# A change to a kernel

A Trainium2 kernel in Tile for eight cores. Each change is traced through the code before it is run; then its result is given, and at the end why.

## The reference

~~~python
import math
import jax, jax.numpy as jnp
from jax import lax
import numpy as np
D_MODEL = 2048
BATCH = 1
SEQ = 1024
DEPTH = 1
HEAD_DIM = 64
N_Q_HEADS = D_MODEL // 128
N_KV_HEADS = 4
Q_PER_KV = N_Q_HEADS // N_KV_HEADS
ATTN_W = N_Q_HEADS * HEAD_DIM
KV_W = N_KV_HEADS * HEAD_DIM
WINDOW = 128
BLOCK = 128
SSM_W = D_MODEL // 2
GROUP = 16
N_GROUPS = SSM_W // GROUP
STATE = 64
IN_SIZES = (ATTN_W, KV_W, KV_W, ATTN_W, SSM_W, SSM_W, D_MODEL, D_MODEL)
IN_W = sum(IN_SIZES)
NORM_EPS = 1e-6
kernel_name = "hybrid_swa_sink_s5_gated_merge"
def rms_norm(x, w):
    xf = x.astype(jnp.float32)
    y = xf * lax.rsqrt(jnp.mean(xf * xf, axis=-1, keepdims=True) + NORM_EPS)
    return (y * w.astype(jnp.float32)).astype(x.dtype)
def sliding_window_attention(q, k, v, sinks):
    b, l = q.shape[0], q.shape[1]
    nb = l // BLOCK
    qb = q.reshape(b, nb, BLOCK, N_KV_HEADS, Q_PER_KV, HEAD_DIM)
    kb = k.reshape(b, nb, BLOCK, N_KV_HEADS, HEAD_DIM)
    vb = v.reshape(b, nb, BLOCK, N_KV_HEADS, HEAD_DIM)
    k_prev = jnp.concatenate([jnp.zeros_like(kb[:, :1]), kb[:, :-1]], axis=1)
    v_prev = jnp.concatenate([jnp.zeros_like(vb[:, :1]), vb[:, :-1]], axis=1)
    kk = jnp.concatenate([k_prev, kb], axis=2)
    vv = jnp.concatenate([v_prev, vb], axis=2)
    scale = 1.0 / math.sqrt(HEAD_DIM)
    scores = jnp.einsum('bnqgrd,bnsgd->bngrqs', qb, kk).astype(jnp.float32) * scale
    q_loc = jnp.arange(BLOCK)[:, None] + BLOCK
    k_loc = jnp.arange(2 * BLOCK)[None, :]
    diff = q_loc - k_loc
    k_abs = (jnp.arange(nb)[:, None, None] - 1) * BLOCK + k_loc[None]
    valid = (diff >= 0)[None] & (diff < WINDOW)[None] & (k_abs >= 0)
    scores = jnp.where(valid[None, :, None, None], scores, -1e30)
    sink = jnp.broadcast_to(
        sinks.astype(jnp.float32).reshape(1, 1, N_KV_HEADS, Q_PER_KV, 1, 1),
        scores.shape[:-1] + (1,))
    probs = jax.nn.softmax(jnp.concatenate([scores, sink], axis=-1), axis=-1)[..., :-1]
    out = jnp.einsum('bngrqs,bnsgd->bnqgrd', probs.astype(v.dtype), vv)
    return out.reshape(b, l, ATTN_W)
def s5_ssm(u, A_re, A_im, log_dt, B_re, B_im, C_re, C_im, D_skip):
    dt = jnp.exp(log_dt)[:, None]
    mag = jnp.exp(dt * A_re)
    ab_re = mag * jnp.cos(dt * A_im)
    ab_im = mag * jnp.sin(dt * A_im)
    num_re = ab_re - 1.0
    num_im = ab_im
    den = A_re * A_re + A_im * A_im
    cf_re = (num_re * A_re + num_im * A_im) / den
    cf_im = (num_im * A_re - num_re * A_im) / den
    bu_re = jnp.einsum('blgh,gph->blgp', u, B_re)
    bu_im = jnp.einsum('blgh,gph->blgp', u, B_im)
    b_re = cf_re * bu_re - cf_im * bu_im
    b_im = cf_re * bu_im + cf_im * bu_re
    a_re = jnp.broadcast_to(ab_re, b_re.shape)
    a_im = jnp.broadcast_to(ab_im, b_im.shape)
    def combine(e1, e2):
        a1r, a1i, b1r, b1i = e1
        a2r, a2i, b2r, b2i = e2
        return (a2r * a1r - a2i * a1i,
                a2r * a1i + a2i * a1r,
                a2r * b1r - a2i * b1i + b2r,
                a2r * b1i + a2i * b1r + b2i)
    _, _, s_re, s_im = lax.associative_scan(combine, (a_re, a_im, b_re, b_im), axis=1)
    y = (jnp.einsum('blgp,ghp->blgh', s_re, C_re)
         - jnp.einsum('blgp,ghp->blgh', s_im, C_im)
         + D_skip * u)
    return y
def setup_float32(seed: int = 0) -> dict:
    key = jax.random.key(0)
    ks = jax.random.split(key, 20)
    f32 = jnp.float32
    n = jnp.arange(STATE, dtype=f32)
    x = jax.random.normal(ks[0], (BATCH, SEQ, D_MODEL), f32)
    norm_w = 1.0 + 0.02 * jax.random.normal(ks[1], (D_MODEL,), f32)
    w_in = jax.random.normal(ks[2], (D_MODEL, IN_W), f32) * D_MODEL ** -0.5
    q_norm_w = 1.0 + 0.02 * jax.random.normal(ks[3], (HEAD_DIM,), f32)
    k_norm_w = 1.0 + 0.02 * jax.random.normal(ks[4], (HEAD_DIM,), f32)
    sinks = jax.random.normal(ks[5], (N_Q_HEADS,), f32)
    w_attn_proj = jax.random.normal(ks[6], (ATTN_W, D_MODEL), f32) * ATTN_W ** -0.5
    A_re = -0.5 + 0.01 * jax.random.normal(ks[7], (N_GROUPS, STATE), f32)
    A_im = math.pi * n[None, :] + 0.01 * jax.random.normal(ks[8], (N_GROUPS, STATE), f32)
    log_dt = jax.random.uniform(ks[9], (N_GROUPS,), f32, math.log(1e-3), math.log(1e-1))
    b_scale = (2.0 * GROUP) ** -0.5
    B_re = jax.random.normal(ks[10], (N_GROUPS, STATE, GROUP), f32) * b_scale
    B_im = jax.random.normal(ks[11], (N_GROUPS, STATE, GROUP), f32) * b_scale
    c_scale = (2.0 * STATE) ** -0.5
    C_re = jax.random.normal(ks[12], (N_GROUPS, GROUP, STATE), f32) * c_scale
    C_im = jax.random.normal(ks[13], (N_GROUPS, GROUP, STATE), f32) * c_scale
    D_skip = jax.random.normal(ks[14], (N_GROUPS, GROUP), f32)
    w_glu = jax.random.normal(ks[15], (SSM_W, 2 * SSM_W), f32) * SSM_W ** -0.5
    b_glu = 0.01 * jax.random.normal(ks[16], (2 * SSM_W,), f32)
    w_ssm_proj = jax.random.normal(ks[17], (SSM_W, D_MODEL), f32) * SSM_W ** -0.5
    w_out = jax.random.normal(ks[18], (D_MODEL, D_MODEL), f32) * D_MODEL ** -0.5
    return {"x": x, "norm_w": norm_w, "w_in": w_in, "q_norm_w": q_norm_w,
            "k_norm_w": k_norm_w, "sinks": sinks, "w_attn_proj": w_attn_proj,
            "A_re": A_re, "A_im": A_im, "log_dt": log_dt, "B_re": B_re, "B_im": B_im,
            "C_re": C_re, "C_im": C_im, "D_skip": D_skip, "w_glu": w_glu,
            "b_glu": b_glu, "w_ssm_proj": w_ssm_proj, "w_out": w_out}
def reference_float32(x, norm_w, w_in, q_norm_w, k_norm_w, sinks, w_attn_proj, A_re, A_im,
              log_dt, B_re, B_im, C_re, C_im, D_skip, w_glu, b_glu, w_ssm_proj, w_out):
    b, l, _ = x.shape
    split_pts = list(np.cumsum(IN_SIZES)[:-1])
    f32 = jnp.float32
    for _layer in range(DEPTH):
        h = rms_norm(x, norm_w)
        proj = h @ w_in
        q, k, v, a_gate, u, z, g_a, g_s = jnp.split(proj, split_pts, axis=-1)
        q = rms_norm(q.reshape(b, l, N_Q_HEADS, HEAD_DIM), q_norm_w)
        k = rms_norm(k.reshape(b, l, N_KV_HEADS, HEAD_DIM), k_norm_w)
        v = v.reshape(b, l, N_KV_HEADS, HEAD_DIM)
        attn = sliding_window_attention(q, k, v, sinks)
        y_a = (attn * jax.nn.silu(a_gate)) @ w_attn_proj
        u_g = u.reshape(b, l, N_GROUPS, GROUP).astype(f32)
        y_ssm = s5_ssm(u_g, A_re.astype(f32), A_im.astype(f32), log_dt.astype(f32),
                       B_re.astype(f32), B_im.astype(f32), C_re.astype(f32),
                       C_im.astype(f32), D_skip.astype(f32))
        y_ssm = jax.nn.gelu(y_ssm.reshape(b, l, SSM_W)).astype(x.dtype)
        glu_a, glu_b = jnp.split(y_ssm @ w_glu + b_glu, 2, axis=-1)
        y_s = (glu_a * jax.nn.sigmoid(glu_b) * jax.nn.silu(z)) @ w_ssm_proj
        merged = jax.nn.sigmoid(g_a) * y_a + jax.nn.sigmoid(g_s) * y_s
        x = x + merged @ w_out
    return x
_drawn_inputs = setup_float32
def setup_float32(seed=0):
    import zlib
    import numpy as np
    out = dict(_drawn_inputs(seed))
    spreads = {}
    factors = {'norm_w': 8.0,
     'q_norm_w': 8.0,
     'k_norm_w': 8.0,
     'sinks': 120.986,
     'A_re': 64.0,
     'A_im': 64.0,
     'log_dt': 64.0,
     'B_re': 64.0,
     'B_im': 64.0,
     'C_re': 64.0,
     'C_im': 64.0,
     'b_glu': 56.206}
    for name, (base, spread) in spreads.items():
        noise = np.random.default_rng([zlib.crc32(name.encode()), seed]).standard_normal(out[name].shape)
        drawn = base * np.exp(spread * noise) if base else spread * noise
        out[name] = __import__('jax').numpy.asarray(drawn.astype(out[name].dtype))
    for name, factor in factors.items():
        out[name] = (out[name] * factor).astype(out[name].dtype)
    return out
def setup_inputs():
    return {k: jnp.asarray(v).astype(jnp.bfloat16) for k, v in setup_float32(0).items()}
def reference(**inputs):
    out = reference_float32(**{k: v.astype(jnp.float32) for k, v in inputs.items()})
    return jax.tree.map(lambda v: v.astype(jnp.bfloat16), out)
~~~

## The kernel

This version passes the check below. Parts that the changes do not touch are left out, as marked.

~~~python
import math
from concourse import mybir
import concourse.bass as bass
from concourse.replica_groups import PhysicalAddress, get_dma_mask_from_physical, logical_to_physical_core_id
BF = mybir.dt.bfloat16
F32 = mybir.dt.float32
AF = mybir.ActivationFunctionType
ALU = mybir.AluOpType
AX = mybir.AxisListType
MAGIC = 12582912.0
TURN = 6.283185
PIECES = [(0, 2), (2, 2), (4, 4), (8, 4), (12, 4)]
GROUPS = [list(range(8))]
SEGS = [(0, 256), (256, 256), (512, 200), (712, 184), (896, 128)]
def input_shard_spec():
    r = ("core_a", "core_b", "hbm")
    return {
        "x": (None, r, None),
        "A_re": (r, None), "A_im": (r, None), "log_dt": (r,),
        "B_re": (r, None, None), "B_im": (r, None, None),
        "C_re": (r, None, None), "C_im": (r, None, None),
        "D_skip": (r, None), "sinks": (r,),
        "w_attn_proj": (None, r), "w_ssm_proj": (None, r),
    }
def kernel(tc, ins, outs):
    nc = tc.nc
    V, A, G, T = nc.vector, nc.scalar, nc.gpsimd, nc.tensor
    out = outs[0].rearrange("o t d -> (o t) d")
    x = ins["x"].rearrange("o t d -> (o t) d")
    w_in = ins["w_in"].rearrange("(k p) n -> p k n", p=128)
    w_glu = ins["w_glu"].rearrange("(k p) n -> p k n", p=128)
    w_out = ins["w_out"].rearrange("(k p) n -> p k n", p=128)
    w_ap = ins["w_attn_proj"].rearrange("(k p) n -> p k n", p=128)
    w_sp = ins["w_ssm_proj"].rearrange("(k p) n -> p k n", p=128)
    def chip(arm):
        first = arm.logical - arm.logical % 8
        return arm.logical % 8, [logical_to_physical_core_id(first + r, arm.node_id_4, trn_type="TRN2") for r in range(8)]
    def engines(a, b):
        return bin(get_dma_mask_from_physical(a, b)).count("1")
    def after(dma, inst):
        tc.add_manual_dep(dma.ins, inst.ins.name, mybir.DependencyInfo(
            mybir.DependencyClass.Sync, mybir.DependencyReason.DATA), reason="load order")
    from contextlib import ExitStack
    with ExitStack() as st:
        st.enter_context(nc.allow_non_contiguous_dma(reason="small parameter loads"))
        st.enter_context(nc.allow_low_precision(reason="bf16 operands"))
        cst = st.enter_context(tc.sbuf_pool(name="cst", bufs=1))
# ... lines 48 to 50 left out
        def R(kb, shape, dt, name):
            return reg.tile(shape, dt, name=name, offset=int(kb * 1024))
        ps = st.enter_context(tc.psum_pool(name="ps", bufs=1))
        aux = ["aux0", "aux1", "aux2"]
        def bank(tag, shape=(128, 512), dt=F32):
            slot = tag
            if tag == "aux":
                slot = aux.pop(0)
                aux.append(slot)
            return ps.tile(list(shape), dt, name=tag, tag=slot, bufs={"mm": 2, "att": 3}.get(tag, 1))
        ET = mybir.EngineType
# ... lines 62 to 64 left out
        nw16 = cst.tile([16, 128], BF, name="nw16")
        for a, b in XP3:
            nc.sync.dma_start(out=xs[:, a:b], in_=x[:, a:b])
        nc.sync.dma_start(out=nw16[:], in_=ins["norm_w"].rearrange("(k p) -> k p", p=128))
        pid = nc.sync.partition_id()
        quad = pid // 2
        odd = pid % 2
        def load_w(name, off, kb, n=128):
            t = R(kb, [128, 16, n], BF, name)
            d = nc.sync.dma_start(out=t[:], in_=w_in[:, :, bass.ds(pid * n + off, n)])
            return t, d
        ldt = cst.tile([128, 8], BF, name="ldt")
        A.dma_start(out=ldt[:], in_=ins["log_dt"][:].unsqueeze(0).to_broadcast([128, 8]))
        pid_a = A.partition_id()
        wu = R(32, [128, 16, 128], BF, "wu")
        A.dma_start(out=wu[:, 0:12], in_=w_in[:, 0:12, bass.ds(pid_a * 128 + 2560, 128)])
        wqkv = R(36, [128, 16, 192], BF, "wqkv")
        nc.sync.dma_start(out=wqkv[:, 0:4, 0:128], in_=w_in[:, 0:4, bass.ds(pid * 128, 128)])
        cl = cst.tile([128, 2, 2, 64], BF, name="cl")
        for i, nm in enumerate(("C_re", "C_im")):
            nc.sync.dma_start(out=cl[:, i, 0], in_=ins[nm].rearrange("g h p -> (g h) p"))
        dsk8 = cst.tile([8, 16], BF, name="dsk8")
        nc.sync.dma_start(out=dsk8[:], in_=ins["D_skip"][:, :])
        bri = cst.tile([128, 2, 8, 16], BF, name="bri")
        nc.sync.dma_start(out=bri[64:128, 1], in_=ins["B_im"].rearrange("g p h -> p g h"))
        idf = cst.tile([128, 128], F32, name="idf")
        G.memset(idf[:], 1.0)
        G.affine_select(out=idf[:], in_=idf[:], pattern=[[-1, 128]], compare_op=ALU.is_equal, fill=0.0, base=0, channel_multiplier=1)
        a8 = cst.tile([8, 2, 64], BF, name="a8")
        G.dma_start(out=a8[:, 0], in_=ins["A_re"][:, :])
        G.dma_start(out=a8[:, 1], in_=ins["A_im"][:, :])
        idb = cst.tile([128, 128], BF, name="idb")
        hp = tc.manual_schedule(engines={ET.DVE, ET.PE, ET.Pool, ET.Activation})
        hp.__enter__()
        V.tensor_copy(idb[:], idf[:])
        def load_b(i, nm, hfs=(0, 1)):
            for hf in hfs:
                G.dma_start(out=bri[64 * hf:64 * hf + 64, i], in_=ins[nm].rearrange("g p h -> p g h"))
        mhalf = cst.tile([128, 8], F32, name="mhalf")
        V.memset(mhalf[:], -0.5)
        NT = 17
        ntab = cst.tile([128, NT], F32, name="ntab")
        G.iota(ntab[:, 0:9], pattern=[[1, 9]], base=0, channel_multiplier=0, allow_small_or_imprecise_dtypes=True)
        G.iota(ntab[:, 9:17], pattern=[[-1, 8]], base=7, channel_multiplier=0, allow_small_or_imprecise_dtypes=True)
        ctab = cst.tile([128, 128], F32, name="ctab")
        G.iota(ctab[:], pattern=[[1, 128]], base=0, channel_multiplier=0, allow_small_or_imprecise_dtypes=True)
        ph = cst.tile([128, 4], F32, name="ph")
        V.memset(ph[0:64, 0:1], 0.25)
        V.memset(ph[64:128, 0:1], 0.0)
        V.memset(ph[0:64, 1:2], 0.5)
        V.memset(ph[64:128, 1:2], 0.25)
        V.memset(ph[0:64, 2:3], 1.0)
        V.memset(ph[64:128, 2:3], -1.0)
        V.memset(ph[:, 3:4], 0.25 * TURN)
        ss = cst.tile([128, 4], F32, name="ss")
        rs = cst.tile([128, 1], F32, name="rs")
        dtb = cst.tile([128, 8], F32, name="dtb")
        r8 = cst.tile([8, 2, 2, 64], BF, name="r8")
        prm = cst.tile([128, 2, 8], F32, name="prm")
        ZT = cst.tile([128, 2, 8], F32, name="ZT")
        dg = cst.tile([128, 128], BF, name="dg")
        nwf = cst.tile([128, 16], F32, name="nwf")
        junk = R(88, [128, 2048], BF, "junk")
        hm = [R(160 + k0 / 4, [128, n, 128], BF, f"hm{k0}") for k0, n in PIECES]
        hT = [R(2 * k0, [128, 8, n, 128], BF, f"hT{k0}") for k0, n in PIECES]
        at = {k0 + i: (j, i) for j, (k0, n) in enumerate(PIECES) for i in range(n)}
        def H(k, r0, r1=None):
            j, i = at[k]
            return hT[j][:, r0, i] if r1 is None else hT[j][:, r0:r1, i]
        kT = R(124, [128, 8, 128], BF, "kT")
        vb = big.tile([128, 8, 64], BF, name="vb")
        xcm = tc.collective(replica_groups=GROUPS, shared_outs=[t[:] for t in hT] + [kT[:], vb[:]], sems=len(PIECES) + 2)
        xcc = xcm.__enter__()
        load_b(0, "B_re")
        load_b(1, "B_im", (0,))
        def square(e, i, a, b):
            if e is V:
                V.scalar_tensor_tensor(out=junk[:, a:b], in0=xs[:, a:b], scalar=1.0, in1=xs[:, a:b], op0=ALU.mult, op1=ALU.mult, accum_out=ss[:, i:i + 1])
            else:
                A.activation(out=junk[:, a:b], in_=xs[:, a:b], func=AF.Square, accum_out=ss[:, i:i + 1])
        square(V, 0, 0, 1024)
        square(A, 1, 1280, 1536)
        square(A, 2, 1536, 2048)
        V.scalar_tensor_tensor(out=ss[:, 0:1], in0=ss[:, 0:1], scalar=2048e-6, in1=ss[:, 1:2], op0=ALU.add, op1=ALU.add)
        square(V, 3, 1024, 1280)
        V.scalar_tensor_tensor(out=rs[:], in0=ss[:, 2:3], scalar=ss[:, 0:1], in1=ss[:, 3:4], op0=ALU.add, op1=ALU.add)
        G.tensor_tensor(out=rs[:], in0=rs[:], in1=mhalf[:, 0:1], op=ALU.pow)
        A.activation(out=dtb[:], in_=ldt[:], func=AF.Exp)
        V.tensor_copy(r8[:], a8[:].unsqueeze(2).to_broadcast([8, 2, 2, 64]))
        warm = bank("aux")
        for i in range(24):
            T.matmul(warm[:, 0:128], lhsT=idb[:], rhs=idb[:], start=True, stop=True)
        warm = bank("aux")
        for i in range(3):
            T.matmul(warm[:], lhsT=idb[:], rhs=xs[:, 0:512], start=True, stop=True)
        pp = bank("aux", [128, 2, 8], BF)
        for j in range(2):
            T.transpose(pp[:, j], r8[:, j].rearrange("p a d -> p (a d)"), idb[0:8, 0:8])
        pn = bank("aux", [128, 16], BF)
        T.transpose(pn[:], nw16[:], idb[0:16, 0:16])
        V.tensor_copy(prm[:], pp[:])
        V.tensor_scalar(dg[:], idf[:], rs[:, 0:1], math.sqrt(2048.0), ALU.mult, ALU.mult)
        V.tensor_tensor(out=ZT[:], in0=prm[:], in1=dtb[:].unsqueeze(1).to_broadcast([128, 2, 8]), op=ALU.mult)
        V.tensor_copy(nwf[:], pn[:])
        Z, TH = ZT[:, 0], ZT[:, 1]
        def frac(t, tmp):
            V.tensor_scalar(tmp, t, MAGIC, MAGIC, ALU.add, ALU.subtract)
            V.tensor_tensor(out=t, in0=t, in1=tmp, op=ALU.subtract)
        t88 = cst.tile([128, 8], F32, name="t88")
        thb = TH.unsqueeze(2).to_broadcast([128, 8, NT])
        ntb = ntab[:].unsqueeze(1).to_broadcast([128, 8, NT])
        NA = 16 * NT + 24
        ang = R(80, [128, NA], F32, "ang")
        angt = R(81.25, [128, NA], F32, "angt")
        sn = R(82.5, [128, NA], F32, "sn")
        nth = R(83.75, [128, 8, NT], F32, "nth")
        zn = R(84.5, [128, 8, NT], F32, "zn")
        tn = R(85.25, [128, 8, NT], F32, "tn")
        rc = R(86, [128, 8, NT], F32, "rc")
        mag = R(86.75, [128, 8, NT], F32, "mag")
        XYa = ang[:, 0:16 * NT].rearrange("p (x g n) -> p x g n", x=2, g=8)
        hp4 = []
        for j in range(4):
            p = bank(("att", "aux")[j % 2], [128, 4, 128])
            hp4.append(p)
            for i in range(4):
                k = 4 * j + i
                mx0 = T.matmul(p[:, i], lhsT=xs[:, 128 * k:128 * k + 128], rhs=dg[:], start=True, stop=True)
            if j == 2:
                V.tensor_scalar(TH, TH, 1.0 / (2 * math.pi), None, ALU.mult)
                frac(TH, t88[:])
                V.tensor_tensor(out=zn[:], in0=Z.unsqueeze(2).to_broadcast([128, 8, NT]), in1=ntb, op=ALU.mult)
                A.activation(out=tn[:], in_=zn[:], func=AF.Tanh, scale=0.5)
            for m, (k0, n) in enumerate(PIECES):
                if k0 // 4 != j:
                    continue
                if j % 2 == 0:
                    hm0 = V.tensor_tensor(out=hm[m][:], in0=p[:, k0 % 4:k0 % 4 + n], in1=nwf[:, k0:k0 + n].unsqueeze(2).to_broadcast([128, n, 128]), op=ALU.mult)
                else:
                    for i in range(n):
                        ev = A.activation(out=hm[m][:, i], in_=p[:, i], func=AF.Copy, scale=nwf[:, k0 + i:k0 + i + 1])
                        if j == 1 and i == 1:
                            after(nc.sync.dma_start(out=wqkv[:, 4:8, 0:128], in_=w_in[:, 4:8, bass.ds(pid * 128, 128)]), ev)
            if j == 1:
                after(nc.sync.dma_start(out=wu[:, 12:16], in_=w_in[:, 12:16, bass.ds(pid * 128 + 2560, 128)]), ev)
                after(nc.sync.dma_start(out=wqkv[:, 8:12, 0:128], in_=w_in[:, 8:12, bass.ds(pid * 128, 128)]), ev)
        dsin = cst.tile([128, 1], F32, name="dsin")
        A.activation(out=dsin[:], in_=ph[:, 1:2], func=AF.Sin)
        warm = bank("aux")
        for i in range(4):
            T.matmul(warm[:], lhsT=idb[:], rhs=xs[:, 0:512], start=True, stop=True)
        V.tensor_copy(cl[:, :, 1], cl[:, :, 0])
        d8 = cst.tile([8, 8, 16], BF, name="d8")
        V.tensor_copy(d8[:], dsk8[:].unsqueeze(1).to_broadcast([8, 8, 16]))
        V.tensor_tensor(out=nth[:], in0=thb, in1=ntb, op=ALU.mult)
        for i in range(2):
            V.tensor_scalar(XYa[:, i], nth[:], ph[:, i:i + 1], None, ALU.add)
        misc = ang[:, 16 * NT:].rearrange("p (a g) -> p a g", a=3)
        V.tensor_scalar(misc[:, 0], TH, 0.25, None, ALU.add)
        V.tensor_copy(misc[:, 1], TH)
        V.tensor_scalar(misc[:, 2], TH, 0.5, None, ALU.mult)
        frac(ang[:], angt[:])
        mask = cst.tile([128, 256], BF, name="mask")
        incs = []
        for j in range(len(PIECES)):
            incs.append(xcc.remote_dma_broadcast_einops(hT[j][:], hm[j][:], remote_sem=xcc.sems[j], repeat="R p k t -> S p R k t"))
        G.memset(mask[:], 0.0)
        G.affine_select(out=mask[:], in_=mask[:], pattern=[[-1, 256]], compare_op=ALU.is_ge, fill=-1e30, base=128, channel_multiplier=1)
        G.affine_select(out=mask[:], in_=mask[:], pattern=[[1, 256]], compare_op=ALU.is_gt, fill=-1e30, base=0, channel_multiplier=-1)
        V.tensor_scalar(rc[:], tn[:], -1.0, 1.0, ALU.mult, ALU.add)
        V.reciprocal(out=rc[:], in_=rc[:])
        psi = cst.tile([128, 8], F32, name="psi")
        V.tensor_scalar(psi[:], TH, 8.0, None, ALU.mult)
        frac(psi[:], t88[:])
        V.tensor_scalar(psi[:], psi[:], ph[:, 2:3], None, ALU.mult)
        V.scalar_tensor_tensor(out=mag[:], in0=tn[:], scalar=1.0, in1=rc[:], op0=ALU.add, op1=ALU.mult)
        xcc.wait_inc(xcc.sems[0], incs[0], acquire=[hT[0][:]])
        pu = [bank("mm") for _ in range(2)]
        def u_piece(k0, n):
            for hf in range(2):
                for k in range(k0, k0 + n):
                    m = T.matmul(pu[hf][:], lhsT=wu[:, k], rhs=H(k, 4 * hf, 4 * hf + 4), start=(k == 0), stop=(k == 15))
            return m
        gate = u_piece(*PIECES[0])
        pc = bank("aux", [128, 2, 128], BF)
        for i in range(2):
            T.transpose(pc[:, i], cl[:, i].rearrange("p a d -> p (a d)"), idb[:])
        pd = bank("aux", [128, 8], BF)
        T.transpose(pd[:], d8[:].rearrange("p t h -> p (t h)"), idb[0:8, 0:8])
        A.activation(out=sn[:], in_=ang[:], func=AF.Sin, scale=TURN)
        em1 = cst.tile([128, 8], F32, name="em1")
        V.scalar_tensor_tensor(out=em1[:], in0=tn[:, :, 1], scalar=2.0, in1=rc[:, :, 1], op0=ALU.mult, op1=ALU.mult)
        cri = R(94.25, [128, 2, 8, 16], F32, "cri")
        V.tensor_scalar(cri[:].rearrange("p i g h -> p (i g h)"), pc[:].rearrange("p i m -> p (i m)"), ph[:, 2:3], None, ALU.mult)
        dsk = cst.tile([128, 8], BF, name="dsk")
        V.tensor_copy(dsk[:], pd[:])
        sm = sn[:, 16 * NT:].rearrange("p (a g) -> p a g", a=3)
        XY = R(92, [128, 2, 8, NT], F32, "XY")
        V.tensor_tensor(out=XY[:], in0=sn[:, 0:16 * NT].rearrange("p (x g n) -> p x g n", x=2, g=8),
                        in1=mag[:].unsqueeze(1).to_broadcast([128, 2, 8, NT]), op=ALU.mult)
        nr = cst.tile([128, 2, 8], F32, name="nr")
        na = cst.tile([128, 2, 8], F32, name="na")
        den = cst.tile([128, 8], F32, name="den")
        cf = cst.tile([128, 2, 8], F32, name="cf")
        V.tensor_tensor(out=nr[:, 0], in0=em1[:], in1=sm[:, 0], op=ALU.mult)
        V.tensor_tensor(out=na[:, 0], in0=sm[:, 2], in1=sm[:, 2], op=ALU.mult)
        V.scalar_tensor_tensor(out=nr[:, 0], in0=na[:, 0], scalar=-2.0, in1=nr[:, 0], op0=ALU.mult, op1=ALU.add)
        V.tensor_tensor(out=nr[:, 1], in0=mag[:, :, 1], in1=sm[:, 1], op=ALU.mult)
        V.tensor_tensor(out=na[:], in0=prm[:], in1=prm[:], op=ALU.mult)
        V.tensor_tensor(out=den[:], in0=na[:, 0], in1=na[:, 1], op=ALU.add)
        V.reciprocal(out=den[:], in_=den[:])
        V.tensor_tensor(out=na[:], in0=nr[:], in1=prm[:], op=ALU.mult)
        V.tensor_tensor(out=cf[:, 0], in0=na[:, 0], in1=na[:, 1], op=ALU.add)
        V.tensor_tensor(out=na[:, 0], in0=nr[:, 1], in1=prm[:, 0], op=ALU.mult)
        V.tensor_tensor(out=na[:, 1], in0=nr[:, 0], in1=prm[:, 1], op=ALU.mult)
        V.tensor_tensor(out=cf[:, 1], in0=na[:, 0], in1=na[:, 1], op=ALU.subtract)
        V.tensor_tensor(out=cf[:], in0=cf[:], in1=den[:].unsqueeze(1).to_broadcast([128, 2, 8]), op=ALU.mult)
        cfb = cf[:].unsqueeze(3).to_broadcast([128, 2, 8, 8])
        XP = R(93.25, [128, 4, 8, 8], F32, "XP")
        Xd, Yd = XY[:, 0, :, 9:17], XY[:, 1, :, 9:17]
        V.tensor_tensor(out=XP[:, 0:2], in0=XY[:, :, :, 9:17], in1=cfb, op=ALU.mult)
        V.tensor_tensor(out=XP[:, 0], in0=XP[:, 0], in1=XP[:, 1], op=ALU.add)
        V.tensor_tensor(out=XP[:, 2], in0=Yd, in1=cf[:, 0].unsqueeze(2).to_broadcast([128, 8, 8]), op=ALU.mult)
        V.tensor_tensor(out=XP[:, 3], in0=Xd, in1=cf[:, 1].unsqueeze(2).to_broadcast([128, 8, 8]), op=ALU.mult)
        V.tensor_tensor(out=XP[:, 2], in0=XP[:, 2], in1=XP[:, 3], op=ALU.subtract)
        WT = R(164, [128, 8, 9, 16], BF, "WT")
# ... lines 291 to 295 left out
                            in1=bri[:, i].unsqueeze(2).to_broadcast([128, 8, 8, 16]), op=ALU.mult)
        V.tensor_tensor(out=WT[:, :, 0:8].rearrange("p g n h -> p g (n h)"), in0=wt2[:, 0], in1=wt2[:, 1], op=ALU.add)
        rot = R(128, [128, 2, 1024], F32, "rot")
        rtmp = R(136, [128, 1024], F32, "rtmp")
        for g in range(8):
            A.activation(out=rot[:, 1, 128 * g:128 * g + 128], in_=ctab[:], func=AF.Copy, scale=psi[:, g:g + 1])
        frac(rot[:, 1], rtmp[:])
        A.activation(out=rot[:, 0], in_=rot[:, 1], func=AF.Abs)
        A.activation(out=rot[:, 1], in_=rot[:, 1], func=AF.Sin, scale=TURN)
        A.activation(out=rot[:, 0], in_=rot[:, 0], func=AF.Sin, scale=-TURN, bias=ph[:, 3:4])
        swp = cst.tile([128, 128], BF, name="swp")
        V.tensor_copy(swp[:, 0:64], idb[:, 64:128])
        V.tensor_copy(swp[:, 64:128], idb[:, 0:64])
        V0 = R(155.5, [128, 8, 9, 16], BF, "V0")
        vt2 = R(144, [128, 2, 8, 144], F32, "vt2")
        def v0_part(i):
            if i < 2:
                G.tensor_tensor(out=vt2[:, i].rearrange("p g (n h) -> p g n h", h=16),
                                in0=XY[:, i, :, 0:9].unsqueeze(3).to_broadcast([128, 8, 9, 16]),
                                in1=cri[:, i].unsqueeze(2).to_broadcast([128, 8, 9, 16]), op=ALU.mult)
            else:
                G.tensor_tensor(out=V0[:].rearrange("p g n h -> p g (n h)"), in0=vt2[:, 0], in1=vt2[:, 1], op=ALU.add)
        for j in range(1, len(PIECES)):
            xcc.wait_inc(xcc.sems[j], incs[j], acquire=[hT[j][:]])
            if j < 4:
                v0_part(j - 1)
        hp.__exit__(None, None, None)
        pqs, hls = {}, {}
        for i in range(3):
            pqs[i] = bank("att", [128, 2, 192])
        pqs[3] = bank("aux", [128, 2, 192])
        held = aux.pop()
        def q_piece(k0, n, parts=(0, 1, 2, 3)):
            for i in parts:
                for b in range(2):
                    for k in range(k0, k0 + n):
                        T.matmul(pqs[i][:, b, 0:128], lhsT=H(k, 2 * i + b), rhs=wqkv[:, k, 0:128],
                                 start=(k == 0 and b == 0), stop=(k == 15 and b == 1))
        for j, (k0, n) in enumerate(PIECES):
            if j:
                u_piece(k0, n)
            if j < 4:
                q_piece(k0, n)
        after(nc.sync.dma_start(out=wqkv[:, 12:16, 0:128], in_=w_in[:, 12:16, bass.ds(pid * 128, 128)]), gate)
        after(nc.sync.dma_start(out=wqkv[:, :, 128:192], in_=w_in[:, :, bass.ds(quad * 64 + odd * 256 + 1024, 64)]), gate)
        kqw = cst.tile([128, 2, 64], BF, name="kqw")
        snk = cst.tile([128, 2], BF, name="snk")
        after(nc.sync.dma_start(out=kqw[:, 0], in_=ins["k_norm_w"][:].unsqueeze(0).to_broadcast([128, 64])), gate)
        after(nc.sync.dma_start(out=kqw[:, 1], in_=ins["q_norm_w"][:].unsqueeze(0).to_broadcast([128, 64])), gate)
        after(nc.sync.dma_start(out=snk[:], in_=ins["sinks"][:].unsqueeze(0).to_broadcast([128, 2])), gate)
        wa, d = load_w("wa", 1536, 48)
        after(d, gate)
        wz, d = load_w("wz", 3584, 44)
        after(d, gate)
        wg = R(68, [128, 8, 2, 128], BF, "wg")
        for i in range(2):
            d = nc.sync.dma_start(out=wg[:, :, i], in_=w_glu[:, :, bass.ds(pid * 128 + 1024 * i, 128)])
            after(d, gate)
        bglu = cst.tile([128, 2], BF, name="bglu")
        for i in range(2):
            nc.sync.dma_start(out=bglu[:, i:i + 1], in_=ins["b_glu"][:].unsqueeze(1)[bass.ds(pid * 128 + 1024 * i, 128), :])
        wga, d = load_w("wga", 4608, 52, 256)
        after(d, gate)
        wgs, d = load_w("wgs", 6656, 60, 256)
        after(d, gate)
        wap = R(72, [128, 8, 256], BF, "wap")
        after(nc.sync.dma_start(out=wap[:], in_=w_ap), gate)
        wsp = R(76, [128, 8, 256], BF, "wsp")
        after(nc.sync.dma_start(out=wsp[:], in_=w_sp), gate)
        kw = cst.tile([128, 64], F32, name="kw")
        snkf = cst.tile([128, 2], F32, name="snkf")
# ... lines 367 to 372 left out
        def kv_part(i):
            for b in range(2):
                for k in range(16):
                    m = T.matmul(pqs[i][:, b, 128:192], lhsT=H(k, 2 * i + b), rhs=wqkv[:, k, 128:192], start=(k == 0), stop=(k == 15))
            return m
        rqs = {}
        def norm_a(i):
            pq = pqs[i]
            q3 = pq[:].rearrange("p j (s d) -> p j s d", s=3)
            sq = R(96 + 1.5 * (i % 2), [128, 2, 3, 64], F32, f"sq{i}")
            A.activation(out=sq[:], in_=q3, func=AF.Square)
            rq = wk.tile([128, 2, 3], F32, name="rq", tag="rq", bufs=4)
            V.tensor_reduce(out=rq[:], in_=sq[:], axis=AX.X, op=ALU.add)
            V.tensor_scalar(rq[:], rq[:], 1.0 / 64, 1e-6, ALU.mult, ALU.add)
            G.tensor_tensor(out=rq[:].rearrange("p j s -> p (j s)"), in0=rq[:].rearrange("p j s -> p (j s)"), in1=mhalf[:, 0:6], op=ALU.pow)
            A.activation(out=vs[:, 2 * i:2 * i + 2], in_=pq[:, :, 128:192], func=AF.Copy)
            rqs[i] = rq
        def norm_b(i):
# ... lines 391 to 395 left out
            kh = ks[:, 2 * i:2 * i + 2]
            A.activation(out=kh[:, :, 0], in_=qn[:, :, 2], func=AF.Copy)
            V.tensor_tensor(out=kh[:, :, 1], in0=qn[:, :, 2], in1=kh[:, :, 0], op=ALU.subtract)
            hl = R(102 + 2 * (i % 2), [128, 2, 2, 2, 2, 64], BF, f"hl{i}")
            for e in range(2):
                qb = qn[:, :, e].unsqueeze(2).to_broadcast([128, 2, 2, 64])
                A.activation(out=hl[:, :, e, 0], in_=qb, func=AF.Copy)
                V.tensor_tensor(out=hl[:, :, e, 1], in0=qb, in1=hl[:, :, e, 0], op=ALU.subtract)
            hls[i] = hl
        def t_q(i):
            p = bank("att", [128, 2, 4, 128], BF)
            for j in range(2):
                for e in range(2):
                    for s in range(2):
                        T.transpose(p[:, j, 2 * e + s], hls[i][:, j, e, s].rearrange("p a d -> p (a d)"), idb[:])
            if i % 2 == 0:
                V.tensor_copy(qT[:, 2 * i:2 * i + 2], p[:])
            else:
                A.activation(out=qT[:, 2 * i:2 * i + 2], in_=p[:], func=AF.Copy)
        def swap_kv():
            p = bank("att", [128, 8, 128], BF)
            for b in range(8):
                T.transpose(p[:, b], ks[:, b].rearrange("p a d -> p (a d)"), idb[:])
            A.activation(out=kTs[:, 0:4], in_=p[:, 0:4], func=AF.Copy)
            V.tensor_copy(kTs[:, 4:8], p[:, 4:8])
            for arm in tc.SwitchCoreId([ET.Pool], n=256):
# ... lines 422 to 424 left out
                for p in (first, first + 1):
                    to = PhysicalAddress.from_phys(phys[p], node_id=arm.node_id_4)
                    xcc.remote_dma(dst[:], src[:], remote_sem=xcc.sems[len(PIECES) + sem], pid=to.pnc, routing_id=to.rid,
                                  dma_engine_mask=get_dma_mask_from_physical(phys[rank], phys[p]))
                for i, t in enumerate((kT, vb)):
                    xcc.wait_inc(xcc.sems[len(PIECES) + i], engines(phys[first + i], phys[rank]), acquire=[t[:]])
            xcm.__exit__(None, None, None)
        sa = big.tile([128, 1024], BF, name="sa")
        zs = big.tile([128, 1024], BF, name="zs")
        mg = {}
        def silu2(s, hf):
            def done(p):
                t = wk.tile([128, 512], BF, name="ta", tag="gt", bufs=4)
                A.activation(out=t[:], in_=p[:], func=AF.Tanh, scale=0.5)
                V.scalar_tensor_tensor(out=s[:, 512 * hf:512 * hf + 512], in0=t[:], scalar=1.0, in1=p[:], op0=ALU.add, op1=ALU.mult)
            return done
        def gate_of(hf, i, m, f):
            def done(p):
                g = R(36 + 4 * hf + 2 * i + m, [128, 512], BF, f"mg{hf}{i}{m}")
                A.activation(out=g[:], in_=p[:], func=AF.Tanh, scale=0.5)
                V.tensor_scalar(g[:], g[:], f, f, ALU.mult, ALU.add)
                mg[hf, i, m] = g
            return done
# ... lines 448 to 450 left out
        def filler():
            for w, c0, hf, done in units:
                p = bank("mm")
                for k in range(16):
                    T.matmul(p[:], lhsT=w[:, k, c0:c0 + 128], rhs=H(k, 4 * hf, 4 * hf + 4), start=(k == 0), stop=(k == 15))
                    if k == 15:
                        done(p)
                    yield
        fl = filler()
        done_f = [0]
        def F(n):
            done_f[0] += n
            for _ in range(n):
                next(fl)
        uT = R(160, [128, 1024], BF, "uT")
        ub = R(157.75, [128, 8, 8, 16], BF, "ub")
        U = R(175, [128, 8, 128], BF, "U")
        WS = R(168, [128, 8, 192], BF, "WS")
        def ssm_a0():
            V.tensor_copy(uT[:, 0:512], pu[0][:])
            V.tensor_copy(uT[:, 512:1024], pu[1][:])
        def ssm_ws():
            pw = bank("aux", [128, 8, 128], BF)
            for g in range(8):
                T.transpose(pw[:, g], WT[:, g, 0:8].rearrange("p n h -> p (n h)"), idb[:])
            A.activation(out=WS[:, :, 0:128], in_=pw[:], func=AF.Copy)
            V.tensor_copy(WS[:, :, 128:192], pw[:, :, 0:64])
        def ssm_a():
            ptc = bank("aux", [128, 8, 128], BF)
            uv = uT[:].rearrange("p (c t) -> p t c", t=8)
            for t in range(8):
                T.transpose(ptc[:, t], uv[:, t], idb[:])
            for i in range(2):
                src = ptc[:, 4 * i:4 * i + 4].rearrange("p t (g h) -> p t g h", g=8)
                dst = ub[:, :, 4 * i:4 * i + 4].rearrange("p g t h -> p t g h")
                if i == 0:
                    V.tensor_copy(dst, src)
                else:
                    A.activation(out=dst, in_=src, func=AF.Copy)
        def ssm_b():
            pt = bank("aux", [128, 8, 128], BF)
            for g in range(8):
                T.transpose(pt[:, g], ub[:, g].rearrange("p t h -> p (t h)"), idb[:])
            V.tensor_copy(U[:, 0:4], pt[:, 0:4])
            A.activation(out=U[:, 4:8], in_=pt[:, 4:8], func=AF.Copy)
        w1 = R(136, [128, 1024], F32, "w1")
        w2 = R(140, [128, 1024], F32, "w2")
# ... lines 498 to 504 left out
        TP = R(173, [128, 8, 128], BF, "TP")
        def ssm_c(g4):
            sl = slice(512 * g4, 512 * g4 + 512)
            for sw, (dst, tab) in enumerate(((w1, 0), (w2, 1))):
                p = bank("aux")
                for i in range(4):
                    g = 4 * g4 + i
                    T.matmul(p[:, 128 * i:128 * i + 128], lhsT=WS[:, g, 64 * sw:64 * sw + 128], rhs=U[:, g], start=True, stop=True)
                V.tensor_tensor(out=dst[:, sl], in0=p[:], in1=rot[:, tab, sl], op=ALU.mult)
        def ssm_cs(g4):
            sl = slice(512 * g4, 512 * g4 + 512)
            V.tensor_tensor(out=w1[:, sl], in0=w1[:, sl], in1=w2[:, sl], op=ALU.add)
            V.tensor_tensor_scan(rr[:, sl], m8[:].rearrange("p g c -> p (g c)")[:, sl], w1[:, sl], 0.0, ALU.mult, ALU.add)
            A.activation(out=rrb[:, sl], in_=rr[:, sl], func=AF.Copy)
        def ssm_d(g4):
            sl = slice(512 * g4, 512 * g4 + 512)
            gs4 = slice(4 * g4, 4 * g4 + 4)
            p = bank("aux")
            G.tensor_tensor(out=d1[:, sl], in0=rr[:, sl], in1=rot[:, 0, sl], op=ALU.mult)
            T.matmul(p[:], lhsT=swp[:], rhs=rrb[:, sl], start=True, stop=True)
            V.tensor_tensor(out=d2[:, sl], in0=p[:], in1=rot[:, 1, sl], op=ALU.mult)
            V.tensor_tensor(out=sp[:, gs4, 1:128], in0=d1[:].rearrange("p (g c) -> p g c", g=8)[:, gs4, 0:127],
                            in1=d2[:].rearrange("p (g c) -> p g c", g=8)[:, gs4, 0:127], op=ALU.subtract)
        def ssm_tp():
            for g4 in range(2):
                p = bank(("aux", "att")[g4], [128, 4, 128])
                T.matmul(p[:], lhsT=idb[:], rhs=DD[:, 4 * g4:4 * g4 + 4], start=True, stop=False)
                for m in range(4):
                    for i in range(4):
# ... lines 534 to 540 left out
                else:
                    A.activation(out=TP[:, 4:8], in_=p[:], func=AF.Copy)
        def ssm_e():
            for g4 in range(2):
                p = bank("aux", [128, 4, 8, 16])
                for i in range(4):
                    g = 4 * g4 + i
                    T.matmul(p[:, i].rearrange("p t h -> p (t h)"), lhsT=U[:, g], rhs=TP[:, g], start=True, stop=False)
                    T.matmul(p[:, i].rearrange("p t h -> p (t h)"), lhsT=sp[:, g], rhs=V0[:, g, 1:9].rearrange("p n h -> p (n h)"), start=False, stop=True)
                A.activation(out=yt[:, :, 4 * g4:4 * g4 + 4].rearrange("p t g h -> p g t h"), in_=p[:], func=AF.Gelu_apprx_tanh)
        def gather(dsts, srcs):
            with tc.collective(replica_groups=GROUPS, shared_outs=[t[:] for t in dsts], sems=len(dsts)) as cc:
                incs = [cc.remote_dma_broadcast_einops(d[:], s, remote_sem=cc.sems[i], repeat="R p f -> S p R f") for i, (d, s) in enumerate(zip(dsts, srcs))]
                for i, d in enumerate(dsts):
                    cc.wait_inc(cc.sems[i], incs[i], acquire=[d[:]])
        yG = [R(80 + 8 * h, [128, 8, 512], BF, f"yG{h}") for h in range(2)]
        def ssm_f():
            py = bank("aux", [128, 8, 128], BF)
            for t in range(8):
                T.transpose(py[:, t], yt[:, t].rearrange("p g h -> p (g h)"), idb[:])
            for hf in range(2):
                dst = ys[:, 512 * hf:512 * hf + 512].rearrange("p (c t) -> p t c", t=8)
                src = py[:, :, 64 * hf:64 * hf + 64]
                if hf == 0:
                    V.tensor_copy(dst, src)
                else:
                    A.activation(out=dst, in_=src, func=AF.Copy)
            gather(yG, [ys[:, 0:512], ys[:, 512:1024]])
        gated = big.tile([128, 1024], BF, name="gated")
        Ps, PTs = {}, {}
        wgates = []
        def scores(gr):
            pS = []
            mx = wk.tile([128, 2, 2], F32, name="mx", tag="mx")
            for j in range(2):
                b = 2 * gr + j
                s0 = 128 if b == 0 else 0
                p = bank("att", [128, 2, 256])
                for e in range(2):
                    for s in range(2):
# ... lines 581 to 588 left out
            nm = wk.tile([128, 2, 2], F32, name="nm", tag="nm")
            sb = snkf[:].unsqueeze(1).to_broadcast([128, 2, 2])
            V.tensor_tensor(out=nm[:], in0=mx[:], in1=sb, op=ALU.max)
            es = wk.tile([128, 2, 2], F32, name="es", tag="es")
            V.tensor_tensor(out=es[:], in0=sb, in1=nm[:], op=ALU.subtract)
            V.tensor_scalar(nm[:], nm[:], -1.0, None, ALU.mult)
            P = R(106 + 2 * (gr % 2), [128, 2, 2, 256], BF, f"P{gr}")
            dn = wk.tile([128, 2, 2], F32, name="dn", tag="dn")
            if gr == 0:
                V.memset(P[:, 0, :, 0:128], 0.0)
            for j in range(2):
                b = 2 * gr + j
                s0 = 128 if b == 0 else 0
                for e in range(2):
                    A.activation(out=P[:, j, e, s0:256], in_=pS[j][:, e, s0:256], func=AF.Exp, bias=nm[:, j, e:e + 1], accum_out=dn[:, j, e:e + 1])
            A.activation(out=es[:], in_=es[:], func=AF.Exp)
            V.tensor_tensor(out=dn[:], in0=dn[:], in1=es[:], op=ALU.add)
            V.reciprocal(out=dn[:], in_=dn[:])
            V.tensor_scalar(dn[:], dn[:], 0.5, None, ALU.mult)
            for j in range(2):
                for e in range(2):
                    V.tensor_scalar(P[:, j, e], P[:, j, e], dn[:, j, e:e + 1], None, ALU.mult)
            Ps[gr] = P
        def t_p(gr):
            for j in range(2):
                b = 2 * gr + j
                pT = bank("aux", [128, 2, 2, 128], BF)
                k0 = 1 if b == 0 else 0
                for e in range(2):
                    for kk in range(k0, 2):
                        T.transpose(pT[:, e, kk], Ps[gr][:, j, e, 128 * kk:128 * kk + 128], idb[:])
                PT = R(110 + j, [128, 2, 2, 128], BF, f"PT{b}")
                if j == 0:
                    A.activation(out=PT[:, :, k0:2], in_=pT[:, :, k0:2], func=AF.Copy)
                else:
                    V.tensor_copy(PT[:, :, k0:2], pT[:, :, k0:2])
                PTs[b] = PT
        def pv(gr):
            po = bank("aux", [128, 2, 128])
            for j in range(2):
                b = 2 * gr + j
                k0 = 1 if b == 0 else 0
                for e in range(2):
                    for kk in range(k0, 2):
                        T.matmul(po[64 * e:64 * e + 64, j], lhsT=vb[:, b - 1 + kk], rhs=PTs[b][:, e, kk], start=(kk == k0), stop=(kk == 1))
            V.tensor_tensor(out=gated[:, 256 * gr:256 * gr + 256], in0=po[:].rearrange("p a b -> p (a b)"), in1=sa[:, 256 * gr:256 * gr + 256], op=ALU.mult)
        aG = [R(96 + 8 * h, [128, 8, 512], BF, f"aG{h}") for h in range(2)]
        bgf = cst.tile([128, 2], F32, name="bgf")
        gl = big.tile([128, 1024], BF, name="gl")
        gG = [R(112 + 8 * h, [128, 8, 512], BF, f"gG{h}") for h in range(2)]
        g1 = [R(160 + 2 * h, [128, 512], F32, f"g1{h}") for h in range(2)]
        def glu(hf):
            sl = slice(512 * hf, 512 * hf + 512)
            pb, pa = bank("att"), bank("aux")
            for i, p in ((1, pb), (0, pa)):
                for k in range(8):
                    T.matmul(p[:], lhsT=wg[:, k, i], rhs=yG[hf][:, k], start=(k == 0), stop=(k == 7))
            t = wk.tile([128, 512], BF, name="tb", tag="gt", bufs=4)
            A.activation(out=t[:], in_=pb[:], func=AF.Tanh, scale=0.5, bias=bgf[:, 1:2])
            V.scalar_tensor_tensor(out=g1[hf][:], in0=pa[:], scalar=bgf[:, 0:1], in1=zs[:, sl], op0=ALU.add, op1=ALU.mult)
            V.scalar_tensor_tensor(out=gl[:, sl], in0=t[:], scalar=1.0, in1=g1[hf][:], op0=ALU.add, op1=ALU.mult)
        mE = {h: [R(168 + 4 * h + 2 * m, [128, 8, 128], BF, f"me{h}{m}") for m in range(2)] for h in range(2)}
        def branch_a(hf):
            pas = [bank("att") for m in range(2)]
            for m in range(2):
                for k in range(8):
                    T.matmul(pas[m][:], lhsT=wap[:, k, 128 * m:128 * m + 128], rhs=aG[hf][:, k], start=(k == 0), stop=(k == 7))
            return pas
        def branch_s(hf, m, pas, cc, sem):
            mt = R(160 + 4 * hf + 2 * m, [128, 4, 2, 128], BF, f"mt{hf}{m}")
            pb = bank("aux")
            for k in range(8):
                T.matmul(pb[:], lhsT=wsp[:, k, 128 * m:128 * m + 128], rhs=gG[hf][:, k], start=(k == 0), stop=(k == 7))
            t1 = wk.tile([128, 512], BF, name="t1", tag="gt", bufs=4)
            t2 = wk.tile([128, 512], BF, name="t2", tag="gt", bufs=4)
            V.tensor_tensor(out=t1[:], in0=pas[m][:], in1=mg[hf, 0, m][:], op=ALU.mult)
            V.tensor_tensor(out=t2[:], in0=pb[:], in1=mg[hf, 1, m][:], op=ALU.mult)
            b4 = lambda t: t[:].rearrange("p (b f) -> p b f", b=4).unsqueeze(2).to_broadcast([128, 4, 2, 128])
            V.tensor_tensor(out=mt[:], in0=b4(t1), in1=b4(t2), op=ALU.add)
            return cc.remote_dma_broadcast_einops(mE[hf][m][:], mt[:].rearrange("p b w f -> p (b w) f"), remote_sem=sem, rearrange="R p S f -> S p R f")
        def output(hf, c0, n):
            p = bank("aux")
            for m in range(2):
                for r in range(8):
                    T.matmul(p[:, 0:n], lhsT=mE[hf][m][:, r], rhs=wo[:, 2 * r + m, c0:c0 + n], start=(m == 0 and r == 0), stop=(m == 1 and r == 7))
            ot = oGs[chunks.index((hf, c0, n))][:, 0]
            V.tensor_tensor(out=ot, in0=p[:, 0:n], in1=xo[:, hf, c0:c0 + n], op=ALU.add)
            return ot
        def store(hf, c0, n, oG):
            nc.sync.dma_start(out=out[512 * hf:512 * hf + 512, 2 * c0:2 * c0 + 2 * n].rearrange("(b p) c -> p b c", p=128),
                              in_=oG[:].rearrange("p (b w) c -> p b (w c)", w=2))
# ... lines 680 to 683 left out
        DD = R(171, [128, 8, 128], BF, "DD")
# ... lines 685 to 690 left out
        after(V.tensor_tensor(out=kw[:], in0=kqw[:, 0], in1=kqw[:, 1], op=ALU.mult), kv0)
# ... lines 692 to 781 left out
        NC = len(chunks)
# ... lines 783 to 785 left out
            def to_rank0(idx):
                for arm in tc.SwitchCoreId([ET.Pool, ET.SP], n=256):
                    rank, phys = chip(arm)
                    to = PhysicalAddress.from_phys(phys[0], node_id=arm.node_id_4)
                    inc = sum(engines(p, phys[0]) for p in phys[1:])
                    for i in idx:
                        if rank:
                            cc.remote_dma(oGs[i][:, rank], ots[i], remote_sem=cc.sems[2 + i], pid=to.pnc, routing_id=to.rid,
                                          dma_engine_mask=get_dma_mask_from_physical(phys[rank], phys[0]))
                        else:
                            cc.wait_inc(cc.sems[2 + i], inc, acquire=[oGs[i][:]])
                            store(*chunks[i], oGs[i])
# ... lines 798 to 808 left out
~~~

## The check

Each version is built for the chip and then run in the instruction-level simulator with its race detector on. The run must end, and the outputs must be finite and agree with the reference within bounds. A version can fail by a data race, a semaphore race, a deadlock, NaN or inf, wrong values, a read of memory that it has not written, or a refusal by the build. The simulator fills memory that was never written with NaN and refuses most reads of bytes that still belong to an earlier tile. Tile gives a tile its slot at its first write; tiles of one tag take their slots in the order in which the code first writes them, while other ready work may be reordered; a deadlock over slots is found when the kernel is built. The race detector takes semaphore waits and drains, with what follows from them, as order. Queue order serves between TensorE's matmuls and transposes, except in the row-tile case below; on another engine it does not order a compute instruction's write after an earlier compute instruction's read, whatever the distance. It also counts as data races, when nothing orders them, two engines on one PSUM bank and 32-partition quadrant, reads included; two matmuls from different row tiles of one tiling mode into one bank and quadrant; and two Pool instructions in which different Q7 cores both read or both write the same 16 partitions, the cores being counted from each operand's start partition. A wait on an engine's compute instruction covers its earlier compute instructions. Most reads of SBUF or PSUM bytes last written under another tensor's name are refused, padding included.

## Change 1, to the kernel above

~~~diff
--- before.py
+++ after.py
@@ -9,7 +9,7 @@
 AX = mybir.AxisListType
 MAGIC = 12582912.0
 TURN = 6.283185
-PIECES = [(0, 2), (2, 2), (4, 4), (8, 4), (12, 4)]
+PIECES = [(0, 1), (1, 1), (2, 2), (4, 2), (6, 2), (8, 4), (12, 4)]
 GROUPS = [list(range(8))]
 SEGS = [(0, 256), (256, 256), (512, 200), (712, 184), (896, 128)]
 def input_shard_spec():
@@ -183,6 +183,7 @@
         rc = R(86, [128, 8, NT], F32, "rc")
         mag = R(86.75, [128, 8, NT], F32, "mag")
         XYa = ang[:, 0:16 * NT].rearrange("p (x g n) -> p x g n", x=2, g=8)
+        dsin = cst.tile([128, 1], F32, name="dsin")
         hp4 = []
         for j in range(4):
             p = bank(("att", "aux")[j % 2], [128, 4, 128])
@@ -195,6 +196,8 @@
                 frac(TH, t88[:])
                 V.tensor_tensor(out=zn[:], in0=Z.unsqueeze(2).to_broadcast([128, 8, NT]), in1=ntb, op=ALU.mult)
                 A.activation(out=tn[:], in_=zn[:], func=AF.Tanh, scale=0.5)
+            if j == 3:
+                A.activation(out=dsin[:], in_=ph[:, 1:2], func=AF.Sin)
             for m, (k0, n) in enumerate(PIECES):
                 if k0 // 4 != j:
                     continue
@@ -202,14 +205,12 @@
                     hm0 = V.tensor_tensor(out=hm[m][:], in0=p[:, k0 % 4:k0 % 4 + n], in1=nwf[:, k0:k0 + n].unsqueeze(2).to_broadcast([128, n, 128]), op=ALU.mult)
                 else:
                     for i in range(n):
-                        ev = A.activation(out=hm[m][:, i], in_=p[:, i], func=AF.Copy, scale=nwf[:, k0 + i:k0 + i + 1])
-                        if j == 1 and i == 1:
+                        ev = A.activation(out=hm[m][:, i], in_=p[:, k0 % 4 + i], func=AF.Copy, scale=nwf[:, k0 + i:k0 + i + 1])
+                        if k0 == 4 and i == 1:
                             after(nc.sync.dma_start(out=wqkv[:, 4:8, 0:128], in_=w_in[:, 4:8, bass.ds(pid * 128, 128)]), ev)
-            if j == 1:
-                after(nc.sync.dma_start(out=wu[:, 12:16], in_=w_in[:, 12:16, bass.ds(pid * 128 + 2560, 128)]), ev)
-                after(nc.sync.dma_start(out=wqkv[:, 8:12, 0:128], in_=w_in[:, 8:12, bass.ds(pid * 128, 128)]), ev)
-        dsin = cst.tile([128, 1], F32, name="dsin")
-        A.activation(out=dsin[:], in_=ph[:, 1:2], func=AF.Sin)
+            if j == 2:
+                after(nc.sync.dma_start(out=wu[:, 12:16], in_=w_in[:, 12:16, bass.ds(pid * 128 + 2560, 128)]), hm0)
+                after(nc.sync.dma_start(out=wqkv[:, 8:12, 0:128], in_=w_in[:, 8:12, bass.ds(pid * 128, 128)]), hm0)
         warm = bank("aux")
         for i in range(4):
             T.matmul(warm[:], lhsT=idb[:], rhs=xs[:, 0:512], start=True, stop=True)
@@ -245,19 +246,20 @@
                 for k in range(k0, k0 + n):
                     m = T.matmul(pu[hf][:], lhsT=wu[:, k], rhs=H(k, 4 * hf, 4 * hf + 4), start=(k == 0), stop=(k == 15))
             return m
-        gate = u_piece(*PIECES[0])
-        pc = bank("aux", [128, 2, 128], BF)
+        u_piece(*PIECES[0])
+        pcd = bank("aux", [128, 264], BF)
+        pc = pcd[:, 0:256].rearrange("p (i m) -> p i m", i=2)
+        pd = pcd[:, 256:264]
         for i in range(2):
             T.transpose(pc[:, i], cl[:, i].rearrange("p a d -> p (a d)"), idb[:])
-        pd = bank("aux", [128, 8], BF)
-        T.transpose(pd[:], d8[:].rearrange("p t h -> p (t h)"), idb[0:8, 0:8])
+        T.transpose(pd, d8[:].rearrange("p t h -> p (t h)"), idb[0:8, 0:8])
         A.activation(out=sn[:], in_=ang[:], func=AF.Sin, scale=TURN)
         em1 = cst.tile([128, 8], F32, name="em1")
         V.scalar_tensor_tensor(out=em1[:], in0=tn[:, :, 1], scalar=2.0, in1=rc[:, :, 1], op0=ALU.mult, op1=ALU.mult)
         cri = R(94.25, [128, 2, 8, 16], F32, "cri")
-        V.tensor_scalar(cri[:].rearrange("p i g h -> p (i g h)"), pc[:].rearrange("p i m -> p (i m)"), ph[:, 2:3], None, ALU.mult)
+        V.tensor_scalar(cri[:].rearrange("p i g h -> p (i g h)"), pcd[:, 0:256], ph[:, 2:3], None, ALU.mult)
         dsk = cst.tile([128, 8], BF, name="dsk")
-        V.tensor_copy(dsk[:], pd[:])
+        V.tensor_copy(dsk[:], pd)
         sm = sn[:, 16 * NT:].rearrange("p (a g) -> p a g", a=3)
         XY = R(92, [128, 2, 8, NT], F32, "XY")
         V.tensor_tensor(out=XY[:], in0=sn[:, 0:16 * NT].rearrange("p (x g n) -> p x g n", x=2, g=8),
@@ -317,8 +319,8 @@
                 G.tensor_tensor(out=V0[:].rearrange("p g n h -> p g (n h)"), in0=vt2[:, 0], in1=vt2[:, 1], op=ALU.add)
         for j in range(1, len(PIECES)):
             xcc.wait_inc(xcc.sems[j], incs[j], acquire=[hT[j][:]])
-            if j < 4:
-                v0_part(j - 1)
+            if 2 <= j < 5:
+                v0_part(j - 2)
         hp.__exit__(None, None, None)
         pqs, hls = {}, {}
         for i in range(3):
@@ -333,8 +335,12 @@
                                  start=(k == 0 and b == 0), stop=(k == 15 and b == 1))
         for j, (k0, n) in enumerate(PIECES):
             if j:
-                u_piece(k0, n)
-            if j < 4:
+                mu = u_piece(k0, n)
+            if k0 == 2:
+                gate = mu
+            if k0 == 6:
+                q_piece(4, 4)
+            elif k0 not in (4, 12):
                 q_piece(k0, n)
         after(nc.sync.dma_start(out=wqkv[:, 12:16, 0:128], in_=w_in[:, 12:16, bass.ds(pid * 128, 128)]), gate)
         after(nc.sync.dma_start(out=wqkv[:, :, 128:192], in_=w_in[:, :, bass.ds(quad * 64 + odd * 256 + 1024, 64)]), gate)
~~~

### Trace

1. The hunks, in order.
   - `PIECES` goes from 5 to 7 entries. This touches `hm`, `hT`, `at`, the collective's `sems=len(PIECES) + 2`, and `incs`.
   - `dsin` moves up, and its Sin is issued at j == 3.
   - The ACT evacuation reads `p[:, k0 % 4 + i]`, and the first gated load keys on `k0 == 4 and i == 1`.
   - The `wu[:, 12:16]` and `wqkv[:, 8:12]` loads move to j == 2, behind `hm0`.
   - `gate` no longer comes from piece 0. `pc` and `pd` merge into one aux tile `pcd`, so one aux draw disappears.
   - `v0_part` runs for j = 2, 3, 4.
   - The u/q loop sets `gate` at k0 == 2 and merges the q work for pieces 4 and 6.

2. Piece layout. `hm` sits at 160 + k0/4 KiB with 256·n bytes: 160, 160.25, 160.5 (n=2), 161, 161.5, 162 (n=4), 163 to 164. The tiles are contiguous and disjoint, and end where `WT` begins. `hT` sits at 2·k0 KiB with 2·n KiB: 0–2, 2–4, 4–8, 8–12, 12–16, 16–24, 24–32, and `wu` starts at 32. `at` maps k=5 to (3,1), k=7 to (4,1) and k=15 to (6,3). Space and indices agree.

3. Semaphores. There are 9: 0–6 for pieces, and 7 and 8 for kT and vb through `xcc.sems[len(PIECES) + sem]`. The range `for j in range(len(PIECES))` sends all seven. Waits cover 0 (before `pu`) and then 1 to 6, each with its own `incs[j]`. Can one wait be met by another piece's increments? Each piece has its own semaphore, so no. Can cores wait on each other in a ring? On Pool, under the manual order, all seven sends precede the first `wait_inc`, and the data they send, `hm`, comes from local work.

4. Evacuation. At j=0, VectorE takes k0 = 0, 1, 2 with slices p[:,0:1], p[:,1:2], p[:,2:4]. At j=1, ScalarE takes k0=4 (i=0,1 → p 0,1) and k0=6 (→ p 2,3). The old `p[:, i]` would have read blocks 0 and 1 for k0=6; the new index avoids that. At j=2, VectorE takes p[:,0:4]; at j=3, ScalarE takes p 0–3. Every `hm` element is written once, before its broadcast.

5. Moved loads. `ev` is assigned in the statement just above the `k0 == 4` use. `hm0` at j=2 is the (8,4) instruction, assigned before `if j == 2`. Could the SP queue block something that `hm0` needs? `hm0` needs p from TensorE (xs, dg) and nwf. The early loads xs, nw16, cl and dsk8 carry no gate. The new waits sit only on weight loads that matmuls use after the broadcasts, so no cycle closes. The `dsin` Sin reads `ph[:, 1:2]`, whose two halves were memset long before; no printed line reads `dsin`.

6. `pcd` is [128, 264] bf16, 528 bytes, in one bank. `pc` occupies bytes 0–511 and `pd` bytes 512–527. The Trainium skill's PSUM page says a 2-byte transpose writes pairs as 4-byte words, right for even runs on a 4-byte start. The runs are 128, 128 and 8, starting at bytes 0, 256 and 512, so each element lands in place. Such a transpose also clears the bank's bits and overwrites; nothing accumulates in this bank, so clearing costs nothing. Shapes: `d8` flattens to [8,128], giving [128,8] with the identity idb[0:8, 0:8].

7. Could VectorE read `pcd[:, 0:256]` while TensorE still writes `pd` in the same bank and quadrants? That is the collision the merge makes possible, since formerly they were two banks. All three transposes precede the `cri` read in program order and now belong to one tensor. Tile serialises any same-bank pair of two engines within a tensor, so `cri` waits for the `pd` transpose too. Both later reads are VectorE, and no further TensorE write goes to this tile.

8. Row tiles: the `pc` transposes contract over 128 partitions, the `pd` one over 8 starting at partition 0. A conflict needs two different row tiles of one tiling mode in a bank and quadrant. `pd` is the only small-K write here and sits at row 0, while the full-array writes cover all rows. No pair of that kind exists.

9. Aux rotation. Old draws: warm aux0, warm aux1, pp aux2, pn aux0, hp4[1] aux1, hp4[3] aux2, warm aux0, pc aux1, pd aux2, pqs[3] aux0. New: pcd aux1, pqs[3] aux2. `held = aux.pop()` removes the last appended slot, which is pqs[3]'s in both versions, leaving [aux0, aux1]. Later draws are the old pattern renamed. pqs[3]'s slot was used by hp4[3], freed by the ScalarE copies that feed the last broadcast; `pcd` on aux1 is freed by `cri` and `dsk`. No slot is starved.

10. `v0_part`: j=2→0, 3→1, 4→2, so all three parts run and V0 is complete. Parts 0 and 1 need XY and cri. Those come from VectorE after the u_piece(0,1) matmuls, which need only sems[0]; Pool has passed that wait. Nothing there needs Pool's later waits, so no deadlock.

11. The u/q loop by hand. k0=0: q(0,1). k0=1: u, q(1,1). k0=2: u, gate, q(2,2). k0=4: u(4,2) only. k0=6: u(6,2), q(4,4). k0=8: u, q(8,4). k0=12: u only. u covers 0–15 with start at k=0 and stop at k=15; q covers 0–11, exactly as before. In q(0,1), b=0 starts and clears the bank's bits; b=1 at k=0 finds clear bits on its own columns and overwrites; k=1 then adds. Merged q(4,4) reads hT[3] and hT[4], both acquired by waits 3 and 4.

12. `gate` is assigned on the third trip, before its first use after the loop. It depends on hT[2], wu[:, 2:4] (loaded by the first `wu` DMA) and PE work that needs wqkv[:, 0:4], which is ungated. Loads behind `gate` therefore delay without a loop. The q work for k=12–15 is not printed; whether a hidden line indexes `PIECES` by a fixed number cannot be seen and is not guessed.

13. Weighing: no printed place fails. The riskiest new access is VectorE's read of `pcd[:, 0:256]` beside the `pd` transpose in one bank, closed by same-tensor bank serialisation with all three transposes issued first. The residual doubt is the unseen last q piece and the n=1 broadcasts. The forecast is a pass.

Verdict before the run: it passes the check (chance of passing: 83 in 100).

### Result

The version passed the check.

## Why change 1 passed

A near version gave wrong values:

~~~text
AssertionError: relative error 1.190606e+00 > 2e-2
assert 1.1906064152316063 < 0.02
~~~

From that version to this one:

~~~diff
--- before.py
+++ after.py
@@ -206,5 +206,5 @@
                 else:
                     for i in range(n):
-                        ev = A.activation(out=hm[m][:, i], in_=p[:, i], func=AF.Copy, scale=nwf[:, k0 + i:k0 + i + 1])
+                        ev = A.activation(out=hm[m][:, i], in_=p[:, k0 % 4 + i], func=AF.Copy, scale=nwf[:, k0 + i:k0 + i + 1])
                         if k0 == 4 and i == 1:
                             after(nc.sync.dma_start(out=wqkv[:, 4:8, 0:128], in_=w_in[:, 4:8, bass.ds(pid * 128, 128)]), ev)
@@ -248,16 +248,17 @@
             return m
         u_piece(*PIECES[0])
-        pc = bank("aux", [128, 2, 128], BF)
+        pcd = bank("aux", [128, 264], BF)
+        pc = pcd[:, 0:256].rearrange("p (i m) -> p i m", i=2)
+        pd = pcd[:, 256:264]
         for i in range(2):
             T.transpose(pc[:, i], cl[:, i].rearrange("p a d -> p (a d)"), idb[:])
-        pd = bank("aux", [128, 8], BF)
-        T.transpose(pd[:], d8[:].rearrange("p t h -> p (t h)"), idb[0:8, 0:8])
+        T.transpose(pd, d8[:].rearrange("p t h -> p (t h)"), idb[0:8, 0:8])
         A.activation(out=sn[:], in_=ang[:], func=AF.Sin, scale=TURN)
         em1 = cst.tile([128, 8], F32, name="em1")
         V.scalar_tensor_tensor(out=em1[:], in0=tn[:, :, 1], scalar=2.0, in1=rc[:, :, 1], op0=ALU.mult, op1=ALU.mult)
         cri = R(94.25, [128, 2, 8, 16], F32, "cri")
-        V.tensor_scalar(cri[:].rearrange("p i g h -> p (i g h)"), pc[:].rearrange("p i m -> p (i m)"), ph[:, 2:3], None, ALU.mult)
+        V.tensor_scalar(cri[:].rearrange("p i g h -> p (i g h)"), pcd[:, 0:256], ph[:, 2:3], None, ALU.mult)
         dsk = cst.tile([128, 8], BF, name="dsk")
-        V.tensor_copy(dsk[:], pd[:])
+        V.tensor_copy(dsk[:], pd)
         sm = sn[:, 16 * NT:].rearrange("p (a g) -> p a g", a=3)
         XY = R(92, [128, 2, 8, NT], F32, "XY")
@@ -336,10 +337,10 @@
             if j:
                 mu = u_piece(k0, n)
-            if j == 2:
+            if k0 == 2:
                 gate = mu
-            if j < 3 or j == 5:
+            if k0 == 6:
+                q_piece(4, 4)
+            elif k0 not in (4, 12):
                 q_piece(k0, n)
-            elif j == 4:
-                q_piece(4, 4)
         after(nc.sync.dma_start(out=wqkv[:, 12:16, 0:128], in_=w_in[:, 12:16, bass.ds(pid * 128, 128)]), gate)
         after(nc.sync.dma_start(out=wqkv[:, :, 128:192], in_=w_in[:, :, bass.ds(quad * 64 + odd * 256 + 1024, 64)]), gate)
~~~

The change splits the four-block piece at k0 = 4 into `(4, 2), (6, 2)`, while one PSUM tile `p` still holds four blocks of x chunks. Piece (6, 2) must therefore read blocks 2 and 3. The ScalarE line keeps this right: `in_=p[:, k0 % 4 + i]`, with 6 % 4 = 2. VectorE already sliced by `k0 % 4`.

The near version had `in_=p[:, i]`. For k0 = 6 it read blocks 0 and 1, so `hm[4]` held chunks 4 and 5 scaled by the norm weights of chunks 6 and 7, and the broadcast sent that to all cores. Two of sixteen chunks entered every projection wrong yet finite, which fits `relative error 1.190606e+00 > 2e-2`.

The message names no line, but the other differences do not change values. The q conditions give the same calls: 0, 1, 2, then (4,4) at k0 = 6, then 8. The merge of `pc` and `pd` puts the same transposes in one tile. The rule is from the code: the index into a tile must include the piece's offset within it. In the kernel before the change the ScalarE pieces began at 4 and 12, where k0 % 4 is 0, so `p[:, i]` was right there.

The trace in hindsight. The forecast was right. Step 4 decided it: "The old `p[:, i]` would have read blocks 0 and 1 for k0=6" is exactly the near version's fault. Step 10 is false where it says "Pool has passed that wait"; `wait_inc` by default executes nothing and holds no engine, so later accesses to the acquired `hT` wait. Its conclusion of no deadlock stands. The recounts agree: 9 semaphores, 528 bytes for `pcd`, aux slots ending as [aux0, aux1] after the pop, q over chunks 0–11. Step 12 left the unprinted last q piece open, and step 13 also the n=1 broadcasts; the pass settles both for the simulator. A chip run is not run.

To carry over. When a list of pieces is split more finely than the PSUM tile the pieces are read from, check on every engine's evacuation path that the read index includes the piece's offset in that tile, trying a piece that starts mid-tile.
